# A change to a kernel

A Trainium2 kernel in Tile. Each change is traced through the code before it is run; then its result is given, and at the end why.

## The inputs

From the reference program:

~~~python
D_MODEL = 1024
BATCH = 1
SEQ = 1024
DEPTH = 2
DEC_BATCH = 1
DEC_SEQ = 32
PAST_LEN = 1024
CHUNK = 64
Q_BLOCK = 128
D_MIX = D_MODEL
A_HEADS = 8
A_HALF = 32
A_VDIM = 2 * A_HALF
B_HEADS = 4
B_DIM = 64
B_LEFT_CHUNKS = 8
B_REL_CLIP = 128
C_HEADS = 4
C_NOPE = 64
C_ROPE = 32
C_VDIM = 64
C_Q_LORA = 256
C_KV_LORA = 128
ROPE_THETA = 10000.0
T5_BUCKETS = 32
T5_MAX_DIST = 128
MEM_LEN = 256
M_HEADS = 4
M_DIM = 64
D_FF = 2816
CONV_W = 3
EPS = 1e-6
NEG = -1e30
N_MIX_PRE, N_MIX_POST, N_X_PRE, N_X_POST, N_F_PRE, N_F_POST, N_MEM = 0, 1, 2, 3, 4, 5, 6
N_NORMS = 7
IN_SIZES = (A_HEADS * 2 * A_HALF, A_HEADS * 2 * A_HALF, A_HEADS * A_VDIM,
            B_HEADS * B_DIM, B_HEADS * B_DIM, B_HEADS * B_DIM,
            C_Q_LORA, C_KV_LORA, C_ROPE)
IN_OFFSETS = tuple(int(v) for v in np.cumsum(IN_SIZES)[:-1])
D_IN = sum(IN_SIZES)
kernel_name = 'hybrid_chunk_stream_encoder_step'
~~~

The reference program's inputs, by name, type and shape:

~~~text
x_prompt: float32 [1, 1024, 1024]
x_sample: float32 [1, 32, 1024]
cache_a_k: float32 [2, 1, 1024, 8, 64]
cache_a_v: float32 [2, 1, 1024, 8, 64]
cache_b_k: float32 [2, 1, 512, 4, 64]
cache_b_v: float32 [2, 1, 512, 4, 64]
cache_c_latent: float32 [2, 1, 1024, 128]
cache_c_rope_k: float32 [2, 1, 1024, 32]
cache_mem_k: float32 [2, 1, 256, 4, 64]
cache_mem_v: float32 [2, 1, 256, 4, 64]
state_ffn_conv: float32 [2, 1, 2, 2816]
mem_prompt: float32 [1, 256, 1024]
w_in: float32 [2, 1024, 2720]
w_out: float32 [2, 1024, 1024]
norms: float32 [2, 7, 1024]
diff_lambda: float32 [2, 4, 32]
diff_subln: float32 [2, 64]
t5_bias: float32 [32, 8]
band_rel_bias: float32 [2, 4, 257]
mla_q_norm: float32 [2, 256]
mla_w_uq: float32 [2, 256, 384]
mla_kv_norm: float32 [2, 128]
mla_w_ukv: float32 [2, 128, 512]
w_xq: float32 [2, 1024, 256]
w_mk: float32 [2, 1024, 256]
w_mv: float32 [2, 1024, 256]
w_xo: float32 [2, 256, 1024]
w_gate: float32 [2, 1024, 2816]
w_up: float32 [2, 1024, 2816]
conv_w: float32 [2, 3, 2816]
conv_b: float32 [2, 2816]
w_down: float32 [2, 2816, 1024]
~~~

## The kernel

This version passes the check below. Parts that the changes do not touch are left out, as marked.

~~~python
import math
from collections import deque
from contextlib import ExitStack
import numpy as np
import concourse.bass as bass
import concourse.tile as tile
from concourse import mybir
F32 = mybir.dt.float32
F32R = mybir.dt.float32r
AF = mybir.ActivationFunctionType
ALU = mybir.AluOpType
AX = mybir.AxisListType
DEPTH, S, SD, T = 2, 1024, 32, 1056
KT = 8
FT = 22
MEM = 256
EPS = 1e-6
BIG = 1e30
CH = [(0, 352), (352, 352), (704, 352)]
W = 352
XC = [(i * 264, 264) for i in range(4)]
XW = 264
NQ = S // 128
C_NORM, C_SUB, C_QN, C_KVN, C_CONV, C_STATE = 0, 112, 114, 118, 120, 296
NCST = 384
class Enc:
    pipe = []
    def __init__(self, ctx, tc, io):
        self.tc, self.nc, self.io = tc, tc.nc, io
        self.n = 0
        self.sb = ctx.enter_context(tc.tile_pool(name="sb", bufs=1))
        self.pp = ctx.enter_context(tc.tile_pool(name="pp", bufs=1, space=bass.MemoryType.PSUM))
        self.dr = ctx.enter_context(tc.tile_pool(name="dr", bufs=1, space=bass.MemoryType.DRAM))
    BUFS = dict(X=16, V=4, op=4, vr=1, e0=2, e1=1, s=1, b=1, wr=2, wh=3, wl=3, zn=2, ob=2, st=2, qt=3, sm=8,
                strip=2, sst=1, qb=1, sg=1, kn=2, vn=3, sel=3)
    COLS = dict(X=T, V=T, op=T, vr=T + 2, e0=T + 2, e1=T + 2, s=2 * T, b=4 * T, wr=1024, wh=1024, wl=1024, zn=3 * W, ob=512, st=XW,
                qt=2 * XW, sm=8, strip=256, sst=160, qb=256, sg=256, kn=128, vn=256, sel=128)
    def t(self, tag, dt=F32):
        self.n += 1
        return self.sb.tile([128, self.COLS[tag]], dt, tag=tag, bufs=self.BUFS[tag], name=f"{tag}_{self.n}")
    def const(self, shape, name, dt=F32):
        return self.sb.tile(shape, dt, tag=name, bufs=1, name=name)
    PB = dict(g=2, sc=2, tr=2)
    def ps(self, tag):
        self.n += 1
        cols = 1024 if tag == "sc" else 512
        return self.pp.tile([128, cols], F32, tag=tag, bufs=self.PB[tag], name=f"ps_{tag}_{self.n}")
    def dram(self, shape, name, dt=F32):
        return self.dr.tile(shape, dt, tag=name, bufs=1, name=name)
    def dma(self, out, in_):
        return self.nc.sync.dma_start(out, in_)
    def dma_r(self, out, in_):
        return self.nc.gpsimd.dma_start(out, in_)
    def hi(self, eng, out, in_, scale=None):
        nc = self.nc
        if eng == "act":
            if scale is None:
                nc.scalar.activation(out, in_, AF.Copy)
            else:
                nc.scalar.activation(out, in_, AF.Copy, scale=scale)
        elif eng == "dve":
            if scale is None:
                nc.vector.tensor_copy(out, in_)
            else:
                nc.vector.tensor_scalar(out, in_, scale, None, op0=ALU.mult)
        else:
            nc.gpsimd.tensor_copy(out, in_)
    def lo(self, eng, out, in_, hi, scale=None):
        nc = self.nc
        h = hi.bitcast(F32)
        if scale is not None:
            nc.vector.scalar_tensor_tensor(out, in_, scale, h, op0=ALU.mult, op1=ALU.subtract)
        elif eng == "dve":
            nc.vector.tensor_sub(out, in_, h)
        else:
            nc.gpsimd.tensor_sub(out, in_, h)
    def weights(self, src, n=1024, eng="act", rows=128, dest=None):
        raw = self.t("wr")
        self.dma(raw[:rows, :n], src)
        h, lo = dest or (self.t("wh", F32R), self.t("wl", F32R))
        self.hi(eng, h[:rows, :n], raw[:rows, :n])
        self.lo("pool", lo[:rows, :n], raw[:rows, :n], h[:rows, :n])
        return h, lo
    def mm3(self, out, pairs):
        nc = self.nc
        n = len(pairs)
        for i, (wh, wl, xh, xl) in enumerate(pairs):
            nc.tensor.matmul(out, wh, xh, start=(i == 0), stop=False)
            nc.tensor.matmul(out, wh, xl, start=False, stop=False)
            nc.tensor.matmul(out, wl, xh, start=False, stop=(i == n - 1))
    def ln_exp_set(self):
        nc = self.nc
        return nc.scalar.add_instruction(mybir.InstLoadActFuncSet(name=nc.get_next_instruction_name(), act_func_set_id=6))
    def rstd(self, ps, d, r):
        nc = self.nc
        nc.scalar.activation(r, ps, AF.Ln, bias=self.eps, scale=1.0 / d)
        nc.scalar.activation(r, r, AF.Exp, scale=-0.5)
        return r
    def inv_rms(self, tiles, ones, d, w=W, work=None, r=None):
# ... lines 100 to 113 left out
    def setup(self):
        nc, io = self.nc, self.io
        self.cst = self.const([128, NCST], "cst")
        self.dma(self.cst, io["cst"])
        self.ones = self.const([128, 128], "ones")
        nc.vector.memset(self.ones, 1.0)
        self.small = self.const([128, 8], "small")
        self.eps = self.small[:, 0:1]
        nc.vector.memset(self.eps, EPS)
    def setup_attention(self):
        nc, io = self.nc, self.io
        self.ident = self.const([128, 128], "ident")
        self.dma(self.ident, io["ident"])
        self.bd = self.const([128, 128], "bd")
        self.dma(self.bd, io["bd"])
        self.nlam, self.sub = self.small[:, 1:3], self.small[:, 3:5]
        z = self.t("ob")
        lm = z[:, :256]
        src = io["lam"]
        self.dma(lm, bass.AP(tensor=src.tensor, offset=src.offset, ap=[[0, 128], [1, 256]]))
        l4 = lm.rearrange("p (l a b) -> p l a b", l=DEPTH, a=4)
        pr = z[:, 256:384].rearrange("p (l a b) -> p l a b", l=DEPTH, a=2)
        for a in range(2):
            nc.vector.tensor_mul(pr[:, :, a], l4[:, :, 2 * a], l4[:, :, 2 * a + 1])
        sm = self.t("sm")
        nc.vector.reduce_sum(sm[:, 0:4], pr.rearrange("p l a b -> p (l a) b"), axis=AX.X)
        nc.scalar.activation(sm[:, 0:4], sm[:, 0:4], AF.Exp)
        for l in range(DEPTH):
            li = 0.8 - 0.6 * math.exp(-0.3 * l)
            nc.vector.tensor_sub(self.nlam[:, l : l + 1], sm[:, 2 * l + 1 : 2 * l + 2], sm[:, 2 * l : 2 * l + 1])
            nc.vector.tensor_scalar(self.nlam[:, l : l + 1], self.nlam[:, l : l + 1], li, None, op0=ALU.subtract)
            nc.vector.tensor_scalar(self.sub[:, l : l + 1], self.cst[:, C_SUB + l : C_SUB + l + 1],
                                    1.0 - li, None, op0=ALU.mult)
        t5 = self.t("sm")
        self.dma(t5[:32, :8], io["t5"])
        dsel = self.t("ob")[:32, :384]
        self.dma(dsel, io["dsel"])
        p = self.ps("tr")[:8, :384]
        nc.tensor.matmul(p, t5[:32, :8], dsel, start=True, stop=True)
        va = self.t("ob")[:8, :384]
        nc.vector.tensor_copy(va, p)
        self.stripA = self.make_strip(va, 8, "sA")
    def strip_b(self, l):
        nc = self.nc
        tb, v = self.t("ob"), self.t("ob")[:4, :384]
        self.dma(tb[:4, :257], self.io["band"][l])
        nc.vector.memset(v, 0.0)
        nc.vector.tensor_scalar(v[:, 127:383], tb[:4, 0:256], tb[:4, 0:1], -1.0, op0=ALU.subtract, op1=ALU.mult)
        self.stripB = self.make_strip(v, 4, f"sB{l}")
    def make_strip(self, v, h, name):
        d = self.dram([h, 384], name + "v")
        self.dma(d[:, :], v)
        b = self.dram([h, 128, 384], name)
        s = d[:, :]
        self.dma(b[:, :, :], bass.AP(tensor=s.tensor, offset=s.offset, ap=[[384, h], [0, 128], [1, 384]]))
        return b
    def strip_ap(self, b, h, rows, n, nh=None):
        s = b[:, :, :]
        ap = [[383, rows], [1, n]]
        if nh:
            ap = [[128 * 384, nh]] + ap
        return bass.AP(tensor=s.tensor, offset=s.offset + h * 128 * 384 + 127, ap=ap)
    def strip(self, b, h):
        s = self.t("strip")
        self.dma(s, self.strip_ap(b, h, 128, 256))
        self.nc.gpsimd.memset(s[0:64, 192:256], BIG)
        return s
    def mem_setup(self):
        nc, io = self.nc, self.io
        raw = self.t("s")[:, : KT * MEM]
        self.dma(raw, io["mem"])
        mt = [raw[:, k * MEM : k * MEM + MEM] for k in range(KT)]
        w = self.t("e0")
        rs = self.inv_rms(mt, self.ones, 1024.0, MEM, [w[:, i * MEM : i * MEM + MEM] for i in range(4)])
        yield
        self.mk, self.mv = [], []
        for l in range(DEPTH):
            h = [self.t("V", F32R) for _ in range(2)]
            lo = [self.t("V", F32R) for _ in range(2)]
            mn = []
            for k in range(KT):
                g = self.gain(l, 6, k)
                x = self.t("st")[:, :MEM]
                nc.vector.scalar_tensor_tensor(x, mt[k], g, rs, op0=ALU.mult, op1=ALU.mult)
                sl = slice((k % 4) * MEM, (k % 4 + 1) * MEM)
                self.hi("act", h[k // 4][:, sl], x)
                self.lo("pool", lo[k // 4][:, sl], x, h[k // 4][:, sl])
                mn.append((h[k // 4][:, sl], lo[k // 4][:, sl]))
            dk = self.dram([128, 2, MEM], f"mk{l}")
            dv = self.dram([128, 2, MEM], f"mv{l}")
            for which, name in ((0, "w_mk"), (1, "w_mv")):
                for m in range(2):
                    wh, wl = self.weights(io[name][l, m])
                    p = self.ps("g")[:, :MEM]
                    self.mm3(p, [(wh[:, k * 128 : k * 128 + 128], wl[:, k * 128 : k * 128 + 128]) + mn[k]
                                 for k in range(KT)])
                    z = self.t("zn")
                    raw = z[:, :MEM]
                    nc.scalar.activation(raw, p, AF.Copy)
                    self.dma(io["o_mk" if which == 0 else "o_mv"][l, m], raw)
                    if which == 0:
                        self.dma(dk[:, m, :], raw)
                    else:
                        q = self.ps("tr")
                        for k in range(2):
                            nc.tensor.transpose(q[:, k * 128 : k * 128 + 128], raw[:, k * 128 : k * 128 + 128], self.ident)
                        tok = z[:, W : W + MEM]
                        nc.scalar.activation(tok, q[:, :MEM], AF.Copy)
                        self.dma(dv[:, :, m * 128 : m * 128 + 128], tok.rearrange("p (k c) -> p k c", k=2))
                    yield
            self.mk.append(dk)
            self.mv.append(dv)
    def gain(self, l, which, k):
        c = C_NORM + l * 56 + which * 8 + k
        return self.cst[:, c : c + 1]
    def prenorm(self, xs, l, which, xh, xl, lo=("pool",)):
        nc = self.nc
        r = self.inv_rms(xs, self.ones, 1024.0, XW)
        for k in range(KT):
            a = self.t("st")
            nc.vector.scalar_tensor_tensor(a, xs[k], self.gain(l, which, k), r, op0=ALU.mult, op1=ALU.mult)
            self.hi("act", xh[k], a)
            self.lo(lo[k % len(lo)], xl[k], a, xh[k])
    def prenorm_late(self, xs, l, which, xh, xl, r=None):
        nc = self.nc
        for k in range(KT):
            g = self.gain(l, which, k)
            nc.scalar.activation(xh[k], xs[k], AF.Identity, scale=g)
            nc.vector.scalar_tensor_tensor(xl[k], xs[k], g, xh[k].bitcast(F32), op0=ALU.mult, op1=ALU.subtract)
        return self.inv_rms(xs, self.ones, 1024.0, XW, r=r)
    def new_x(self):
        return [self.t("X", F32R) for _ in range(KT)], [self.t("X", F32R) for _ in range(KT)]
    def chunk_pages(self, tag="X"):
        if tag == "b":
            b = self.t("b", F32R)
            pages = [b[:, i * T : i * T + T] for i in range(4)]
        else:
            pages = [self.t("X", F32R) for _ in range(4)]
        aps = [[pages[2 * x + k // 4][:, (k % 4) * XW : (k % 4 + 1) * XW] for k in range(KT)] for x in range(2)]
        return aps[0], aps[1]
    def residual(self, src, cs):
        out = []
        for k in range(0, KT, 2):
            x = self.t("qt").rearrange("p (k c) -> p k c", k=2)
            self.dma(x, src[k : k + 2, :, cs].rearrange("k p c -> p k c"))
            out += [x[:, 0], x[:, 1]]
        return out
    def postnorm(self, ys, l, which, xs, out, store=None):
        nc = self.nc
        r = self.inv_rms(ys, self.ones, 1024.0, XW)
        for k in range(KT):
            nc.vector.scalar_tensor_tensor(ys[k], ys[k], self.gain(l, which, k), r, op0=ALU.mult, op1=ALU.mult)
            (nc.gpsimd if k % 2 else nc.vector).tensor_add(out[k], ys[k], xs[k])
            if store:
                self.dma(store(k), out[k])
    def z_tile(self, l, mt, evac, cols=128):
        wh, wl = self.weights(self.io["w_in"][l, mt])
        for c0, w in CH:
            cs = slice(c0, c0 + w)
            p = self.ps("g")[:cols, :w]
            self.mm3(p, [(wh[:, k * 128 : k * 128 + cols], wl[:, k * 128 : k * 128 + cols], self.Xh[k][:, cs], self.Xl[k][:, cs])
                         for k in range(KT)])
            evac(p, c0, cs)
            yield
    def store2(self, d, hl, cs):
        self.dma(d[:, :, cs].rearrange("x p c -> p x c").bitcast(F32), hl.bitcast(F32))
    def stack(self, d, hl, order, n, cs):
        for i, x in enumerate(order):
            self.dma(d[:, i, :, cs].bitcast(F32), hl[:, x].bitcast(F32))
    def z_q(self, l, mt, scale, d, n):
        def evac(p, c0, cs):
            z = self.t("zn", F32R).rearrange("p (x c) -> p x c", x=3)
            self.hi("act", z[:, 0], p, scale)
            self.lo("dve", z[:, 1], p, z[:, 0], scale)
            self.stack(d, z, (0, 1, 0) if n == 32 else (0, 1), n, cs)
        yield from self.z_tile(l, mt, evac)
    def out_cols(self, dst, raw, c0, first):
        a = max(first, c0)
        if a < c0 + W:
            self.dma(dst[:, a - first : c0 + W - first], raw[:, a - c0 : W])
    def z_k(self, l, mt, dst, first, d, n):
        nc = self.nc
        def evac(p, c0, cs):
            z = self.t("zn", F32R).rearrange("p (x c) -> p x c", x=3)
            raw = z[:, 2].bitcast(F32)
            nc.scalar.activation(raw, p, AF.Copy)
            self.out_cols(dst, raw, c0, first)
            self.hi("dve", z[:, 0], raw)
            self.lo("pool", z[:, 1], raw, z[:, 0])
            self.stack(d, z, (0, 0, 1), n, cs)
        yield from self.z_tile(l, mt, evac)
    def z_v(self, l, mt, dst, first, vn, pages):
        nc = self.nc
        raw = self.t("vr")[:, :T]
        def evac(p, c0, cs):
            nc.scalar.activation(raw[:, cs], p, AF.Copy)
        yield from self.z_tile(l, mt, evac)
        self.dma(dst, raw[:, first:T])
        q = self.ps("tr")
        nc.tensor.transpose(q[:32, :128], raw[:, S:T], self.ident)
        q3 = q[:32, :128].rearrange("p (h d) -> p h d", h=2)
        nc.scalar.activation(vn, q3, AF.Copy)
        for j in range(2):
            v = self.t("V", F32R)[:, :1024].rearrange("p (k h c) -> p k h c", k=4, h=2)
# ... lines 318 to 321 left out
            q4 = q.rearrange("p (k h d) -> p k h d", k=4, h=2)
            self.hi("act", v[:, :, :, 0:64], q4)
            self.lo("dve", v[:, :, :, 64:128], q4, v[:, :, :, 0:64])
            pages.append(v)
        yield
    def transposes(self, e, kts, e0):
        out = []
        for g in range(0, len(kts), 4):
            q = self.ps("tr")
            for i, (kt, s) in enumerate(kts[g : g + 4]):
                c = (kt - e0) * 128
                self.nc.tensor.transpose(q[:, i * 128 : i * 128 + 128], e[:, c : c + 128], self.ident)
            out.append(q)
        return out
    def split_banks(self, banks, kts, aT, half):
        for q, g in zip(banks, range(0, len(kts), 4)):
            s0, n = kts[g][1], len(kts[g : g + 4])
            q3 = q[:, : n * 128].rearrange("p (k c) -> p k c", k=n)
            oh = aT[:, 0, s0 : s0 + n, half * 128 : half * 128 + 128]
            ol = aT[:, 1, s0 : s0 + n, half * 128 : half * 128 + 128]
            self.hi("act", oh, q3)
            self.lo("dve", ol, q3, oh)
    def push(self, stages):
        self.pipe.append([0, stages])
        self.step()
    def step(self):
        todo = []
        for u in self.pipe:
            todo += [(place, f) for age, place, f in u[1] if age == u[0]]
            u[0] += 1
        self.pipe = [u for u in self.pipe if any(age >= u[0] for age, _, _ in u[1])]
        for _, f in sorted(todo, key=lambda x: x[0]):
            f()
    def flush(self):
        while self.pipe:
            self.step()
    def finish_unit(self, t, e, P, box, kts, slots, k0, spans, v, tag, out):
        banks = []
        def turn():
            banks.extend(self.transposes(e(), kts, k0))
        def split():
            if t % 2 == 0:
                box.append(self.aT_tile(slots))
            self.split_banks(banks, kts, box[0], t % 2)
        def product():
            a = self.pv_sum(self.pv(v, box[0], spans, tag), slice(0, 64))
            self.dma(out, a)
        return turn, split, product
    def aT_tile(self, n):
        k = 4 if n <= 4 else 8
        a = self.t("s" if n <= 4 else "b", F32R)
        return a[:, : 512 * k].rearrange("p (x k c) -> p x k c", x=2, k=k)
    PORDER = (2, 0, 3, 1)
    def pv(self, v, aT, spans, tag="tr"):
        nc = self.nc
        p = self.ps(tag)[:, :256]
        n = len(spans)
        for i, (kt, s, a, b) in enumerate(spans):
            nc.tensor.matmul(p[:, a:b], v(kt), aT[:, 0, s, a:b], start=(i == 0), stop=False)
            nc.tensor.matmul(p[:, a:b], v(kt), aT[:, 1, s, a:b], start=False, stop=(i == n - 1))
        return p
    def pv_sum(self, p, rows):
        nc = self.nc
        z = self.t("ob")
        tmp = z[0:64, 0:256]
        a = z[rows, 256:512]
        nc.scalar.activation(tmp, p[64:128, :256], AF.Copy)
        nc.vector.tensor_add(a, p[0:64, :256], tmp)
        return a
    def o_split(self, p, hpos, oh, ol, cs):
        r = slice(64 * hpos, 64 * hpos + 64)
        a = self.pv_sum(p, r)
        self.hi("act", oh[r, cs], a)
        self.lo("pool", ol[r, cs], a, oh[r, cs])
    def softmax_tail(self, sc, n, m, e, z):
        self.nc.scalar.activation(e[:, :n], sc, AF.Exp, bias=m, scale=-1.0, accum_out=z)
    def attn_a(self, l, p, qd, kd, pages, od):
        nc = self.nc
        for h2 in range(2):
            h = 2 * p + h2
            head = {}
            for P in self.PORDER:
                box, tiles = [], {}
                spans = [(k, k, 0, 256) for k in range(2 * P + 1)] + [(2 * P + 1, 2 * P + 1, 128, 256)]
                def load(P=P, tiles=tiles, h=h, h2=h2, head=head):
                    if not head:
                        head["strip"] = self.strip(self.stripA, h)
                        for c in range(2):
                            k = head[c] = self.t("op", F32R)
                            self.dma_r(k[:96, :S], kd[2 * h2 + c, :, :, :S].rearrange("x d c -> (x d) c"))
                    qt = tiles["q"] = self.t("qt", F32R)[:, :512].rearrange("p (c q) -> p c q", c=2)
                    self.dma_r(qt[:96], qd[2 * h2 : 2 * h2 + 2, :, :, P * 256 : P * 256 + 256].rearrange("c x d q -> (x d) c q"))
                for t in (2 * P, 2 * P + 1):
# ... lines 415 to 417 left out
                    for cs in ((1, 0),) if n <= 512 else ((1,), (0,)):
# ... lines 419 to 440 left out
                        def weights(n=n, cs=cs, w=w):
                            sm, sc = w["sm"], w.pop("sc")
                            for c in cs:
                                e = w[c] = self.t("e%d" % c)
                                self.softmax_tail(sc[c], n, sm[:, c : c + 1], e, sm[:, 2 + c : 3 + c])
                                nc.vector.reciprocal(sm[:, 2 + c : 3 + c], sm[:, 2 + c : 3 + c])
                                if c:
                                    nc.gpsimd.tensor_scalar(e[:, :n], e[:, :n], sm[:, 3:4], self.nlam[:, l : l + 1],
                                                            op0=ALU.mult, op1=ALU.mult)
                        def combine(n=n, w=w):
                            nc.vector.scalar_tensor_tensor(w[0][:, :n], w[0][:, :n], w["sm"][:, 2:3], w[1][:, :n],
                                                           op0=ALU.mult, op1=ALU.add)
                        stages = [(2, 5, scores), (3, 1, weights)]
                        if t % 2 == 0 and 1 in cs:
                            stages.append((0, 6, load))
                        if 0 in cs:
                            turn, split, product = self.finish_unit(
# ... lines 458 to 461 left out
                            if t % 2:
                                stages.append((6, 4, product))
                        self.push(stages)
                        yield
    def attn_one(self, t, n, k0, get, qkmm, mask, finish, load):
# ... lines 467 to 484 left out
        def weights():
            sm = w["sm"]
            self.e_tags.rotate(-1)
            e = w["e"] = self.t(self.e_tags[0])
            self.softmax_tail(w.pop("sc"), n, sm[:, 0:1], e, sm[:, 1:2])
            nc.vector.reciprocal(sm[:, 1:2], sm[:, 1:2])
            nc.gpsimd.tensor_scalar(e[:, :n], e[:, :n], sm[:, 1:2], 1.0, op0=ALU.mult, op1=ALU.mult)
        turn, split, product = finish(lambda: w["e"])
        stages = [(2, 5, scores), (3, 1, weights), (self.TURN, 0, turn), (self.TURN, 3, split)]
        if t % 2 == 0:
            stages.append((0, 6, load))
        else:
            stages.append((self.TURN + 1, 4, product))
        self.push(stages)
    TURN = 5
    def attn_b(self, l, p, qd, kd, pages, od):
        nc = self.nc
        for h2 in range(2):
            h = 2 * p + h2
            head = {}
            for P in self.PORDER:
                base = max(0, 2 * P - 4)
                tiles, box = {}, []
                def load(P=P, tiles=tiles, h=h, h2=h2, head=head):
                    if not head:
                        head["strip"] = self.strip(self.stripB, h)
                        kh, kl = head["k"] = [self.t("op", F32R) for _ in range(2)]
                        self.dma_r(kh[:, :S], kd[h2, 0:2, :, :S].rearrange("x d c -> (x d) c"))
                        self.dma_r(kl[:64, :S], kd[h2, 2, :, :S])
                    q = tiles["q"] = self.t("qt", F32R)
                    self.dma_r(q[:, :256], qd[h2, :, :, P * 256 : P * 256 + 256].rearrange("x d c -> (x d) c"))
                lo2 = max(0, 2 * P - 3)
                spans = [(k, k - base, 0, 256) for k in range(lo2, 2 * P + 1)]
                if lo2 > base:
                    spans.append((base, 0, 0, 128))
                spans.append((2 * P + 1, 2 * P + 1 - base, 128, 256))
                for t in (2 * P, 2 * P + 1):
                    def qkmm(out, a, b, t=t, tiles=tiles, head=head):
                        kh, kl = head["k"]
                        qs = tiles["q"][:, (t % 2) * 128 : (t % 2) * 128 + 128]
                        nc.tensor.matmul(out, qs, kh[:, a:b], start=True, stop=False)
                        nc.tensor.matmul(out, qs[:64], kl[:64, a:b], start=False, stop=True)
                    def mask(sc, n, t=t):
                        if t >= 4:
                            nc.vector.memset(sc[64:128, 0:64], BIG)
                    k0 = max(0, t - 4)
                    def finish(e, t=t, P=P, box=box, k0=k0, base=base, spans=spans, h2=h2):
                        return self.finish_unit(
                            t, e, P, box, [(k, k - base) for k in range(k0, t + 1)], 2 * P + 2 - base, k0, spans,
                            lambda kt: pages[kt // 4][:, kt % 4, h2, :], "g",
                            od[64 * h2 : 64 * h2 + 64, P * 256 : P * 256 + 256])
# ... lines 536 to 540 left out
        def mask(sc, n):
            nc.vector.memset(sc[0:64, n - 64 : n], BIG)
        for P in self.PORDER:
            tiles, box = {}, []
            def load(P=P, tiles=tiles):
                if not head:
                    k = head["k"] = [self.t("op", F32R) for _ in range(2)]
                    for r in range(2):
                        self.dma_r(k[r][:96, :S], kd[r, h, :, :S])
                q = tiles["q"] = self.t("qt", F32R)[:, :512].rearrange("p (x q) -> p x q", x=2)
                self.dma_r(q[:96], qd[:, h, :, P * 256 : P * 256 + 256].rearrange("x d c -> d x c"))
            spans = [(kt, kt, 0, 256) for kt in range(2 * P + 1)] + [(2 * P + 1, 2 * P + 1, 128, 256)]
            for t in (2 * P, 2 * P + 1):
                def qkmm(out, a, b, t=t, tiles=tiles):
                    q, k = tiles["q"], head["k"]
                    qs = slice((t % 2) * 128, (t % 2) * 128 + 128)
                    nc.tensor.matmul(out, q[:96, 0, qs], k[0][:96, a:b], start=True, stop=False)
                    nc.tensor.matmul(out, q[:96, 0, qs], k[1][:96, a:b], start=False, stop=False)
                    nc.tensor.matmul(out, q[:96, 1, qs], k[0][:96, a:b], start=False, stop=True)
                def finish(e, t=t, P=P, box=box, spans=spans):
                    return self.finish_unit(
                        t, e, P, box, [(k, k) for k in range(t + 1)], 2 * P + 2, 0, spans,
                        lambda kt: pages[kt // 2][:, kt % 2, h, :], "g",
                        od[64 * (h % 2) : 64 * (h % 2) + 64, P * 256 : P * 256 + 256])
                self.attn_one(t, (t + 1) * 128, 0, lambda: head, qkmm, mask, finish, load)
                yield
    def sample_soft(self, Sg, n, pair=None):
        nc = self.nc
        sm = self.t("sm")
        nc.vector.tensor_reduce(sm[:, 0:1], Sg[:, :n], axis=AX.X, op=ALU.min)
        nc.scalar.activation(Sg[:, :n], Sg[:, :n], AF.Exp, bias=sm[:, 0:1], scale=-1.0, accum_out=sm[:, 1:2])
        nc.vector.reciprocal(sm[:, 1:2], sm[:, 1:2])
        d = self.t("sel")
        if pair is None:
            nc.vector.tensor_scalar(d, self.ident, sm[:, 1:2], None, op0=ALU.mult)
            return d
        nc.vector.tensor_scalar(d[0:64, :64], self.ident[0:64, 0:64], sm[0:64, 1:2], None, op0=ALU.mult)
        nc.vector.tensor_scalar(d[64:128, :64], self.ident[64:128, 64:128], sm[64:128, 1:2], pair[64:128],
                                op0=ALU.mult, op1=ALU.mult)
        return d[:, :64]
    def sample_scores(self, Sg, w, mms, c0, strip, n):
        nc = self.nc
        p = self.ps("g")[:, :w]
        for i, (a, b) in enumerate(mms):
            nc.tensor.matmul(p, a, b, start=(i == 0), stop=(i == len(mms) - 1))
        b0 = n - 160 if strip is not None else n
        cut = min(max(b0 - c0, 0), w)
        if cut > 0:
            nc.scalar.activation(Sg[:, c0 : c0 + cut], p[:, :cut], AF.Copy)
        if cut < w:
            s0 = c0 + cut - b0
            nc.vector.tensor_add(Sg[:, c0 + cut : c0 + w], p[:, cut:w], strip[:, s0 : s0 + w - cut])
# ... lines 593 to 611 left out
    def sample_pv(self, parts, nh):
        nc = self.nc
        p = self.ps("tr")
        for i, (a, v) in enumerate(parts):
            for h in range(nh):
                hs = slice(h * 32, h * 32 + 32)
                nc.tensor.matmul(p[0:64, hs], v(h), a[:, hs], start=(i + h == 0), stop=(i == len(parts) - 1 and h == nh - 1))
        p4 = p[0:64, : nh * 32].rearrange("p (m h q) -> p m h q", h=2, q=32)
        o = self.t("sel")[:, : nh * 16].rearrange("p (m q) -> p m q", q=32)
        nc.scalar.activation(o[0:64], p4[:, :, 0], AF.Copy)
        nc.vector.tensor_copy(o[64:128], p4[:, :, 1])
        return o
    def raw(self, src, rows=128, n=1024, tag="wl"):
        t = self.t(tag)[:rows, :n]
        self.dma(t, src)
        return t
    def sample_a(self, l, p, qd, kd, vn, od):
        nc, io = self.nc, self.io
        k = self.raw(io["cak"][l, p])
        qb = self.t("qb")[:, :128]
# ... lines 632 to 635 left out
        sst = self.t("sst")
# ... lines 637 to 659 left out
        yield
    def qb_heads(self, hi, lo):
        qb = self.t("qb")[:, :256].rearrange("p (m c) -> p m c", m=2)
        self.nc.gpsimd.memset(qb, 0.0)
        for h in range(4):
            r = slice(64 * (h % 2), 64 * (h % 2) + 64)
            self.nc.gpsimd.tensor_add(qb[r, h // 2, 32 * h : 32 * h + 32], hi(h // 2)[r], lo(h // 2)[r])
        return qb
# ... lines 668 to 675 left out
        sst = self.t("sst")
        self.dma(sst, self.strip_ap(self.stripB, 0, 32, 160, nh=4))
        yield
        qb = self.qb_heads(lambda m: sg[:, 0, m, 0], lambda m: sg[:, 0, m, 1])
# ... lines 680 to 707 left out
        qb = self.qb_heads(lambda m: sg[:, m, 0], lambda m: sg[:, m, 1])
# ... lines 709 to 752 left out
    def z_cq(self, l, cq):
        nc = self.nc
        for m in range(2):
            def evac(p, c0, cs, m=m):
                raw = self.t("zn")[:, :W]
                nc.scalar.activation(raw, p, AF.Copy)
                self.dma(cq[m, :, cs], raw)
            yield from self.z_tile(l, 18 + m, evac)
    def z_ckv(self, l, lat, kcd):
        nc, io = self.nc, self.io
        def evac_kv(p, c0, cs):
            z = self.t("zn")
            w = [z[:, i * W : i * W + W] for i in range(3)]
            raw = w[0]
            nc.scalar.activation(raw, p, AF.Copy)
            r = self.inv_rms([raw], self.ones, 128.0, work=w[1:])
            nc.vector.scalar_tensor_tensor(raw, raw, self.cst[:, C_KVN + l : C_KVN + l + 1], r, op0=ALU.mult, op1=ALU.mult)
            self.dma(io["o_lat"][l, :, cs], raw)
            self.dma(lat[:, cs], raw)
# ... lines 772 to 786 left out
        yield from self.z_tile(l, 21, evac_pe, cols=64)
    def c_prep(self, l, lat, kcd, out):
        nc, io = self.nc, self.io
        raw = self.t("X")
# ... lines 791 to 810 left out
        wh, wl = self.weights(io["w_uq"][l])
        qd = self.dram([2, 4, 96, T], f"cqd{l}", F32R)
        scale = -(96.0 ** -0.5)
        def load(c0, w):
            cs = slice(c0, c0 + w)
            rt = self.t("X")[:, :W]
            self.dma(rt, io["rope"][:, cs])
            xp = self.t("X")[:, :T].rearrange("p (x c) -> p x c", x=3)
            self.dma(xp[:, 0:2], cq[:, :, cs].rearrange("m p c -> p m c"))
            return [xp[:, m] for m in range(2)], rt
# ... lines 821 to 867 left out
    def proj_chunk(self, ws, xs, c0, w, evac, tags=("g",)):
        cs = slice(c0, c0 + w)
        for m in range(KT):
            ms = slice(m * 128, m * 128 + 128)
            p = self.ps(tags[m % len(tags)])[:, :w]
            self.mm3(p, [(wh[:, ms], wl[:, ms], xh[:, cs], xl[:, cs]) for (wh, wl), (xh, xl) in zip(ws, xs)])
            evac(m, p)
    def accumulate(self, y, first, cs):
        nc = self.nc
        def evac(m, p):
            if first:
                nc.scalar.activation(y[m][:, cs], p, AF.Copy)
            else:
                nc.vector.tensor_add(y[m][:, cs], y[m][:, cs], p)
        return evac
    def proj_group(self, wsrc, xs, y, first, chunks=CH, tags=("g", "tr")):
        ws = [self.weights(s) for s in wsrc]
        for c0, w in chunks:
            self.proj_chunk(ws, xs, c0, w, self.accumulate(y, first, slice(c0, c0 + w)), tags)
    def new_y(self):
        return [self.t("V" if m < 4 else "op") for m in range(KT)]
    @staticmethod
    def seq(*gens):
        for g in gens:
            yield from g
    @staticmethod
    def both(*gens):
        live = list(gens)
        while live:
            for g in list(live):
                try:
                    next(g)
                except StopIteration:
                    live.remove(g)
                else:
                    yield
    @staticmethod
    def merge(main, n, fill, steps, rest=False):
        done = 0
        for i, _ in enumerate(main):
            while done < (i + 1) * steps // n:
                next(fill, None)
                done += 1
        if rest:
            for _ in fill:
                pass
    def mix(self, l):
# ... lines 915 to 920 left out
        def a_qk(p):
            yield from self.z_q(l, 3 * p, sa, zA[p][0], 32)
            yield from self.z_k(l, 3 * p + 1, io["o_ak"][l, p], 0, zA[p][1], 32)
        def a_v(p):
            yield from self.z_v(l, 3 * p + 2, io["o_av"][l, p], 0, vnA[32 * p : 32 * p + 32, 0:2], zA[p][2])
        def b_qk(p):
            yield from self.z_q(l, 12 + 3 * p, sb_, zB[p][0], 64)
            yield from self.z_k(l, 13 + 3 * p, io["o_bk"][l, p], 512, zB[p][1], 64)
        def b_v(p):
            yield from self.z_v(l, 14 + 3 * p, io["o_bv"][l, p], 512, vnB[0:32, 2 * p : 2 * p + 2], zB[p][2])
        def attn_a(p):
            qd, kd, pages = zA[p]
            return self.attn_a(l, p, qd, kd, pages, od[p])
        def sample_a(p):
            qd, kd, _ = zA[p]
            yield from self.sample_a(l, p, qd, kd, vnA[32 * p : 32 * p + 32, 0:2], od[p])
        O = {}
        def outputs(p, tag="X"):
# ... lines 939 to 943 left out
            for c0, w in CH:
                cs = slice(c0, c0 + w)
                if p < 4:
                    r = self.inv_rms([a[:, cs]], self.bd, 64.0)
                    nc.vector.scalar_tensor_tensor(a[:, cs], a[:, cs], self.sub[:, l : l + 1], r, op0=ALU.mult, op1=ALU.mult)
                self.hi("act", oh[:, cs], a[:, cs])
                self.lo("pool", ol[:, cs], a[:, cs], oh[:, cs])
                yield
        cp, cqs = [], []
        cq = self.dram([2, 128, T], f"cq{l}")
        lat = self.dram([128, T], f"lat{l}")
        kcd = self.dram([2, 4, 96, T], f"kc{l}", F32R)
        first = [self.z_q(l, 0, sa, zA[0][0], 32), self.z_k(l, 1, io["o_ak"][l, 0], 0, zA[0][1], 32), a_v(0)]
        self.pending(first)
        for z in first:
            for _ in z:
                pass
        def attn_b(g):
            return self.attn_b(l, g, zB[g][0], zB[g][1], zB[g][2], od[4 + g])
# ... lines 963 to 979 left out
        def attn_c():
            for h in range(4):
                yield from self.attn_c(l, h, qd, kcd, pages, od[6 + h // 2])
# ... lines 983 to 989 left out
        for _ in outputs(5, "e0"):
# ... lines 991 to 997 left out
    def cross(self, l, y, O):
        nc, io = self.nc, self.io
        scale = -(64.0 ** -0.5)
        wo = [self.weights(io["w_out"][l, k]) for k in (6, 7)]
        page = self.t("s", F32R)
# ... lines 1003 to 1008 left out
        vr = vr.rearrange("p (k h c) -> p k h c", k=2, h=4)
        self.hi("act", v[:, :, :, 0:64], vr)
        self.lo("pool", v[:, :, :, 64:128], vr, v[:, :, :, 0:64])
        xn, q, Ox, F = {}, [], [], {}
        def cols(c):
            return slice(c * XW, c * XW + XW)
        def chunk(c):
            return [t[:, cols(c)] for t in y]
        def a_mm(c):
            self.proj_chunk(wo, O, c * XW, XW, self.accumulate(y, False, cols(c)))
        def a_post(c):
            ys = chunk(c)
            self.postnorm(ys, l, 1, self.residual(self.xcur, cols(c)), ys)
        def a_pre(c):
            xh, xl = self.chunk_pages()
            xn[c] = (xh, xl, self.prenorm_late(chunk(c), l, 2, xh, xl))
        def b(c):
            if not q:
                q.extend(([self.t("X", F32R) for _ in range(2)], [self.t("X", F32R) for _ in range(2)]))
            xh, xl, r = xn.pop(c)
            for m in range(2):
                wh, wl = wq[m]
                p = self.ps("g")[:, :XW]
                self.mm3(p, [(wh[:, k * 128 : k * 128 + 128], wl[:, k * 128 : k * 128 + 128], xh[k], xl[k]) for k in range(KT)])
                a = self.t("st")
                nc.vector.scalar_tensor_tensor(a, p, scale, r, op0=ALU.mult, op1=ALU.mult)
                self.hi("act", q[0][m][:, cols(c)], a)
                self.lo("pool", q[1][m][:, cols(c)], a, q[0][m][:, cols(c)])
        def c_att(P):
            if not Ox:
# ... lines 1039 to 1041 left out
            for t in (2 * P, 2 * P + 1):
# ... lines 1043 to 1054 left out
                for h in range(4):
                    hs = slice(h * 256, h * 256 + 256)
                    nc.scalar.activation(e[:, hs], sc[:, hs], AF.Exp, bias=sm[:, h : h + 1], scale=-1.0,
                                         accum_out=sm[:, 4 + h : 5 + h])
                nc.vector.reciprocal(sm[:, 4:8], sm[:, 4:8])
                for h in range(4):
                    hs = slice(h * 256, h * 256 + 256)
                    nc.gpsimd.tensor_scalar(e[:, hs], e[:, hs], sm[:, 4 + h : 5 + h], 1.0, op0=ALU.mult, op1=ALU.mult)
                yield
                kts = [(i, i) for i in range(8)]
# ... lines 1065 to 1073 left out
        def d_mm(c):
            if not y2:
                y2["w"] = [self.weights(io["w_xo"][l, k]) for k in range(2)]
            s = self.t("s").rearrange("p (k c) -> p k c", k=KT)
            y2[c] = [s[:, k] for k in range(KT)]
            def evac(m, p):
                nc.scalar.activation(y2[c][m], p, AF.Copy)
            self.proj_chunk(y2["w"], [(Ox[0][m], Ox[1][m]) for m in range(2)], c * XW, XW, evac)
        x2 = self.dram([KT, 128, T], f"x2_{l}")
        def d_post(c):
            ys = chunk(c)
            self.postnorm(y2.pop(c), l, 3, ys, ys, lambda k: x2[k, :, cols(c)])
        def d_pre(c):
            if not F:
                F["r"] = self.t("zn")
            F[c] = self.chunk_pages("b" if c == 3 else "X")
            self.prenorm_late(chunk(c), l, 4, *F[c], r=F["r"][:, cols(c)])
        def run(*steps):
            for f, c in steps:
                f(c)
                yield
        def weave(g, h):
            live = [g, h]
            while live:
                for x in list(live):
                    if next(x, self) is self:
                        live.remove(x)
        for _ in run((a_mm, 0), (a_mm, 1), (a_post, 0), (a_pre, 0), (a_mm, 2), (a_post, 1), (b, 0), (a_pre, 1)):
# ... lines 1102 to 1107 left out
    def sample_x(self, l, qh, ql, Oh, Ol):
# ... lines 1109 to 1111 left out
        qb = self.qb_heads(*[lambda m, q=q: q[m][:, S:T].bitcast(F32) for q in (qh, ql)])
# ... lines 1113 to 1117 left out
        aT, _ = self.sample_pt(Sg, 2, d, 128, new=False, tag="ob")
        yield
        o = self.sample_pv([(aT[i], lambda h, i=i: v[:, i * 256 + h * 64 : i * 256 + h * 64 + 64]) for i in range(2)], 4)
        for m in range(2):
            self.hi("act", Oh[m][:, S:T], o[:, m])
            self.lo("pool", Ol[m][:, S:T], o[:, m], Oh[m][:, S:T])
    def ffn(self, l, F, xres, d_mm, d_post, d_pre):
        nc, io = self.nc, self.io
        G = 2
# ... lines 1127 to 1130 left out
        def conv_col(f, j):
            c = C_CONV + (l * FT + f) * 4 + j
            return self.cst[:, c : c + 1]
        def unit(w, c, p):
            wh, wl = w
            xh, xl = F[c]
            self.mm3(p, [(wh[:, k * 128 : k * 128 + 128], wl[:, k * 128 : k * 128 + 128], xh[k], xl[k]) for k in range(KT)])
# ... lines 1138 to 1152 left out
        def conv(f):
# ... lines 1154 to 1157 left out
            for a, b, o in ((0, S, 0), (S, T, 2)):
                nc.scalar.activation(cv[:, a:b], gp[:, a + o : b + o], AF.Identity, bias=conv_col(f, 3), scale=conv_col(f, 2))
            for tap in (1, 0):
                d = 2 - tap
                for a, b, o in ((d, S, 0), (S, T, 2)):
                    nc.vector.scalar_tensor_tensor(cv[:, a:b], gp[:, a + o - d : b + o - d], conv_col(f, tap), cv[:, a:b],
                                                   op0=ALU.mult, op1=ALU.add)
            silu = nc.scalar.activation(cv, cv, AF.Silu)
            if f == FT - 1:
# ... lines 1167 to 1170 left out
        def up_unit(f, c):
            if c == 0:
                wts["u", f] = self.weights(io["w_up"][l, f])
            if c % 2 == 0:
                up[f, c // 2] = self.ps("sc")
            unit(wts["u", f], c, up[f, c // 2][:, (c % 2) * 512 :][:, :XW])
        def hidden(f):
# ... lines 1178 to 1185 left out
            for c in range(2):
                p = up[f, c].rearrange("p (b c) -> p b c", b=2)[:, :, :XW]
                nc.vector.tensor_mul(cv[:, c], cv[:, c], p)
            self.hi("act", hh, gate[f])
            self.lo("pool", hl, gate[f], hh)
            hs[f] = (hh, hl)
        y = None
        def down(g):
            nonlocal y
            if g == 0:
                y = self.new_y()
            self.proj_group([io["w_down"][l, f] for f in range(g * G, g * G + G)],
                            [hs[f] for f in range(g * G, g * G + G)], y, g == 0)
        def seq(*steps):
            for f, a in steps:
                f(*a)
# ... lines 1202 to 1213 left out
                for c in range(4):
                    up_unit(f, c)
            hidden(f)
        ws = [self.weights(io["w_down"][l, f]) for f in range(FT - G, FT)]
        if not last:
            self.Xh, self.Xl = self.new_x()
        def mm(c):
            cs = slice(c * XW, c * XW + XW)
            self.proj_chunk(ws, [hs[f] for f in range(FT - G, FT)], c * XW, XW, self.accumulate(y, False, cs), ("g", "tr"))
        def post(c):
            cs = slice(c * XW, c * XW + XW)
            ys = [t[:, cs] for t in y]
            self.postnorm(ys, l, 5, self.residual(xres, cs), ys, lambda k: x3[k, :, cs])
            if not last:
                self.prenorm(ys, l + 1, 0, [t[:, cs] for t in self.Xh], [t[:, cs] for t in self.Xl])
        seq((mm, (0,)), (mm, (1,)), (post, (0,)), (mm, (2,)), (post, (1,)), (mm, (3,)), (post, (2,)))
        self.xcur = x3
        def pending(first=()):
            for i in range(2):
                for z in first:
                    next(z)
            post(3)
            self.dma(io["o_conv"][l], convo)
        self.pending = pending
    def run(self):
        nc, io = self.nc, self.io
        self.ln_exp_set()
        self.setup()
        self.xcur = io["x"]
        self.Xh, self.Xl = self.new_x()
        xb = self.t("b").rearrange("p (k c) -> p k c", k=4)
        xs = [xb[:, k] for k in range(4)] + [self.t("op") for _ in range(4)]
        def load(c):
            cs = slice(c * XW, c * XW + XW)
            self.dma(xb[:, :, cs], io["x"][0:4, :, cs].rearrange("k p c -> p k c"))
            for k in range(4, KT):
                self.dma(xs[k][:, cs], io["x"][k, :, cs])
        def norm(c):
            cs = slice(c * XW, c * XW + XW)
            self.prenorm([x[:, cs] for x in xs], 0, 0, [t[:, cs] for t in self.Xh], [t[:, cs] for t in self.Xl], ("pool", "dve"))
        for c in range(4):
            load(c)
        norm(0)
        norm(1)
        def pending(first):
            for z in first:
                next(z)
            norm(2)
            self.setup_attention()
            for z in first:
                next(z)
            norm(3)
            mem = self.mem_setup()
            next(mem)
            for z in first:
                next(z)
                for _ in range(2):
                    next(mem)
            for _ in mem:
                pass
        self.pending = pending
        for l in range(DEPTH):
            self.cross(l, *self.mix(l))
        self.pending()
def body(tc, io):
    with ExitStack() as ctx:
        Enc(ctx, tc, io).run()
def _bucket(rel):
    n = np.abs(rel)
    nf = np.maximum(n, 1).astype(np.float32)
    large = 8 + (np.log(nf / np.float32(8)) / np.float32(math.log(16)) * np.float32(8)).astype(np.int32)
    large = np.minimum(large, 15)
    return np.where(rel > 0, 16, 0) + np.where(n < 8, n, large)
def _inputs(i):
    f = np.float32
    i = {k: np.asarray(v) for k, v in i.items()}
    L = DEPTH
    def cols(w):
        n = w.shape[2] // 128
        return w.reshape(L, KT, 128, n, 128).transpose(0, 3, 2, 1, 4).reshape(L, n, 128, 1024)
    a = {}
    x = np.concatenate([i["x_prompt"][0], i["x_sample"][0]], axis=0)
    a["x"] = x.T.reshape(KT, 128, T)
    a["mem"] = i["mem_prompt"][0].T.reshape(KT, 128, MEM).transpose(1, 0, 2).reshape(128, KT * MEM)
    wi = i["w_in"]
    tiles = []
    for p in range(4):
        tiles += [wi[:, :, p * 128 : p * 128 + 128], wi[:, :, 512 + p * 128 : 640 + p * 128],
                  wi[:, :, 1024 + p * 128 : 1152 + p * 128]]
    for p in range(2):
        tiles += [wi[:, :, 1536 + p * 128 : 1664 + p * 128], wi[:, :, 1792 + p * 128 : 1920 + p * 128],
                  wi[:, :, 2048 + p * 128 : 2176 + p * 128]]
    tiles += [wi[:, :, 2304:2432], wi[:, :, 2432:2560], wi[:, :, 2560:2688]]
    pe = wi[:, :, 2688:2720]
    sw = np.concatenate([pe[:, :, 16:], pe[:, :, :16]], axis=2)
    tiles += [np.concatenate([pe, sw, pe, sw], axis=2)]
    a["w_in"] = cols(np.concatenate(tiles, axis=2))
    a["w_out"] = i["w_out"].reshape(L, KT, 128, 1024)
    a["w_xo"] = i["w_xo"].reshape(L, 2, 128, 1024)
    a["w_down"] = i["w_down"].reshape(L, FT, 128, 1024)
    for n in ("w_xq", "w_mk", "w_mv", "w_gate", "w_up"):
        a[n] = cols(i[n])
    uq = i["mla_w_uq"].reshape(L, 2, 128, 4, 96)
# ... lines 1317 to 1329 left out
    a["ckpe"] = i["cache_c_rope_k"][:, 0].transpose(0, 2, 1)
    a["cmk"] = i["cache_mem_k"][:, 0].reshape(L, MEM, 2, 128).transpose(0, 3, 2, 1).reshape(L, 128, 512)
    a["cmv"] = i["cache_mem_v"][:, 0].reshape(L, 2, 128, 256).transpose(0, 2, 1, 3).reshape(L, 128, 512)
    c = np.zeros((128, NCST), f)
# ... lines 1334 to 1357 left out
_OUTS = {
# ... lines 1359 to 1364 left out
    "o_pe": (DEPTH, 32, T),
    "o_mk": (DEPTH, 2, 128, MEM),
    "o_mv": (DEPTH, 2, 128, MEM),
    "o_conv": (DEPTH, 128, FT, 4),
}
def _outputs(r):
    L = DEPTH
    def tok(a, lo, hi, *shape):
        b = a.reshape(L, -1, a.shape[-1])[:, :, lo:hi].transpose(0, 2, 1)
        return np.ascontiguousarray(b.reshape((L, 1, hi - lo) + shape))
    y = r["o_y"].reshape(1024, T).T
    conv = r["o_conv"].transpose(0, 3, 2, 1).reshape(L, 1, 4, FT * 128)
    A, B, M = (8, 64), (4, 64), (4, 64)
    return (
# ... lines 1379 to 1381 left out
        tok(r["o_lat"], 0, S, 128), tok(r["o_pe"], 0, S, 32),
        tok(r["o_mk"], 0, MEM, *M), tok(r["o_mv"], 0, MEM, *M),
        np.ascontiguousarray(conv[:, :, 0:2]),
        tok(r["o_ak"], S, T, *A), tok(r["o_av"], S, T, *A),
# ... lines 1386 to 1389 left out
def _build(nc, arrays):
    io = {}
    for k, v in arrays.items():
        io[k] = nc.dram_tensor("i_" + k, v.shape, F32, kind="ExternalInput").ap()
    for k, s in _OUTS.items():
        io[k] = nc.dram_tensor(k, s, F32, kind="ExternalOutput").ap()
    with tile.TileContext(nc) as tc:
        body(tc, io)
def kernel(**inputs):
    import concourse.bacc as _bacc
    from concourse.bass_utils import run_bass_kernel_spmd as _run
    arrays = _inputs(inputs)
    nc = _bacc.Bacc("TRN2", target_bir_lowering=False, num_devices=1)
    _build(nc, arrays)
    r = _run(nc, [{"i_" + k: v for k, v in arrays.items()}], core_ids=[0])
    return _outputs(r.results[0])
~~~

## The check

Each version is built for the chip and then run in the instruction-level simulator with its race detector on. The run must end, and the outputs must be finite and agree with the reference within bounds. A version can fail by a data race, a semaphore race, a deadlock, NaN or inf, wrong values, a read of memory that it has not written, or a refusal by the build. The simulator fills memory that was never written with NaN and refuses most reads of bytes that still belong to an earlier tile. Tile gives a tile its slot at its first write; tiles of one tag take their slots in the order in which the code first writes them, while other ready work may be reordered; a deadlock over slots is found when the kernel is built.

## Change 1, to the kernel above

~~~diff
--- before.py
+++ after.py
@@ -193,12 +193,12 @@
             mn = []
             for k in range(KT):
                 g = self.gain(l, 6, k)
-                x = self.t("st")[:, :MEM]
-                nc.vector.scalar_tensor_tensor(x, mt[k], g, rs, op0=ALU.mult, op1=ALU.mult)
                 sl = slice((k % 4) * MEM, (k % 4 + 1) * MEM)
-                self.hi("act", h[k // 4][:, sl], x)
-                self.lo("pool", lo[k // 4][:, sl], x, h[k // 4][:, sl])
-                mn.append((h[k // 4][:, sl], lo[k // 4][:, sl]))
+                a, b = h[k // 4][:, sl], lo[k // 4][:, sl]
+                nc.scalar.activation(a, mt[k], AF.Identity, scale=g)
+                nc.vector.scalar_tensor_tensor(b, mt[k], g, a.bitcast(F32), op0=ALU.mult, op1=ALU.subtract)
+                mn.append((a, b))
+            yield
             dk = self.dram([128, 2, MEM], f"mk{l}")
             dv = self.dram([128, 2, MEM], f"mv{l}")
             for which, name in ((0, "w_mk"), (1, "w_mv")):
@@ -209,7 +209,7 @@
                                  for k in range(KT)])
                     z = self.t("zn")
                     raw = z[:, :MEM]
-                    nc.scalar.activation(raw, p, AF.Copy)
+                    nc.vector.tensor_mul(raw, p, rs)
                     self.dma(io["o_mk" if which == 0 else "o_mv"][l, m], raw)
                     if which == 0:
                         self.dma(dk[:, m, :], raw)
@@ -1256,19 +1256,19 @@
         norm(0)
         norm(1)
         def pending(first):
-            for z in first:
+            q, k, v = first
+            mem = self.mem_setup()
+            next(q)
+            norm(2)
+            next(k)
+            self.setup_attention()
+            next(mem)
+            next(mem)
+            next(q)
+            norm(3)
+            for z in (k, q, k, v, v, v):
                 next(z)
-            norm(2)
-            self.setup_attention()
-            for z in first:
-                next(z)
-            norm(3)
-            mem = self.mem_setup()
-            next(mem)
-            for z in first:
-                next(z)
-                for _ in range(2):
-                    next(mem)
+                next(mem)
             for _ in mem:
                 pass
         self.pending = pending
~~~

### Trace

1. The hunks in order.
   - Hunk 1 (`mem_setup`, the `mn` loop): the `st` scratch tile `x` goes. `scalar.activation(..., AF.Identity, scale=g)` writes `a` (tag V, F32R) straight from `mt[k]`. `vector.scalar_tensor_tensor` writes `b`, and a `yield` follows the loop.
   - Hunk 2: the PSUM evacuation of the K and V products moves from a scalar copy to `nc.vector.tensor_mul(raw, p, rs)`, from PSUM tag g into tag zn.
   - Hunk 3 (`pending` in `run`): the interleaving of `q, k, v`, `norm(2)`, `norm(3)`, `setup_attention` and `mem` is rewritten. Tags wr, wh, wl, V, zn, e0, s, g and tr are affected by order only.

2. Values of hunk 1 with hunk 2. Before, the operand was x = mt·g·rs, split into hi and lo, and p = W·x. Now the operand is mt·g, and the output column is multiplied by `rs`.
   - Does `rs` depend on the contraction row? `rs` comes from `inv_rms(mt, self.ones, 1024.0, MEM, ...)`. The matmul against all-ones sums over partitions and gives every output partition the same value, so `rs` varies only by token column.
   - `p` has output feature on partitions and token on its 256 columns, because `mn[k]` is the moving operand. Hence W·(mt·g·rs) = (W·(mt·g))·rs, column by column.
   - The factor is applied once per product, for K and V alike, because the `tensor_mul` stands before the `if which == 0`. The output DMA, the scratch `dk` and the transposes all read `raw` after the scaling.
   - The hi/lo split stays complete: `b` = mt·g − a, with `a` the rounded value as written.

3. Legality of the new instructions.
   - `activation(a, mt[k], AF.Identity, scale=g)`: SBUF in, SBUF F32R out, and a per-partition [128,1] `g` from `cst`. The Trainium skill's ScalarE page gives scale as an immediate or a per-partition pointer and lists cheap functions such as identity as filler in every table set, so no missing-function result arises.
   - `scalar_tensor_tensor(b, mt[k], g, a.bitcast(F32), ...)`: two SBUF tensors and a pointer scalar, all starting at partition 0. The quadrant hang on VectorE therefore cannot apply.
   - `tensor_mul(raw, p, rs)`: the Trainium skill's PSUM page allows one PSUM tensor input per VectorE instruction. `p` is the one in PSUM. Could `rs` be a second? `inv_rms` is left out, but `rstd` reads `ps` and writes a separate `r` through two activations and returns `r`. The caller hands in four SBUF slices of the e0 tile as work, and `z_ckv` likewise uses the result as an ordinary tensor. The printed lines point to SBUF. The shapes are [128,256] for all three.

4. Names. `raw` is first the s tile and is rebound to the zn slice inside the loop. Does layer 1 then read the wrong memory? `mt` is a list of views built before the loop, and hunk 1 reads `mt[k]`, not `raw`. `a`, `b`, `h`, `lo` and `p` are not read under another meaning. In `pending`, `q, k, v = first` unpacks the three-element list built in `mix`; `k` there is a generator and no other use of that name exists in the function.

5. Generator counts; a bare `next` past the end would raise.
   - `z_q` and `z_k` yield once per entry of `CH`: three. `q`: the two direct calls plus one in `(k, q, k, v, v, v)` make three. `k`: one direct plus two make three.
   - `v`: three calls. `z_v` yields three chunks and then one more after its tail, so the tail is left for the `for _ in z` loop in `mix`.
   - `mem` now yields 1 + 2·(1+4) = 11 times. It is advanced 2 + 6 = 8 times, then drained. No StopIteration escapes.

6. Normalised columns before use. `norm(c)` writes columns 264c to 264c+263 of `Xh` and `Xl`; chunks are 0–351, 352–703 and 704–1055.
   - First `next(q)` follows `norm(0)` and `norm(1)`, which cover 0–527: enough. `next(k)` chunk 0: enough.
   - Second `next(q)` reads 352–703 after `norm(2)`, which covers up to 791: enough.
   - `norm(3)` precedes everything else, so `k` chunk 1, `q` chunk 2 and all of `v` find their columns written.

7. Other values that must come first. `self.ident` is written in `setup_attention`. Its readers in `mem` are the transposes for `which == 1`; the first of those runs in the loop's third trip, after `setup_attention`. `z_v`'s transposes run later still. `self.eps` and `cst` come from `setup`.

8. Weight slots: wh=3, wl=3. A generator holds its pair over three chunks, so could a `mem` pair find no slot?
   - After `q` and `k` start: two held. The two direct `mem` steps take none: `inv_rms`, then the layer 0 `mn` loop, which stops at the new `yield`.
   - Trip 1: `k` chunk 1, `mem` w_mk m=0 takes the third pair and finishes its product before yielding.
   - Trip 2: `q` ends and frees one; `mem` m=1 fits. Trip 3: `k` ends; `mem` w_mv m=0.
   - Trip 4: `v` takes one; `mem` w_mv m=1. Trip 5: `mem` runs the layer 1 `mn` loop, no weights. Trip 6: `v` chunk 2, `mem` w_mk again.
   - At most three pairs are live, and each pair's releasing readers precede the next writer in code order. The earlier order held three generators at once; this one holds fewer.

9. V slots: 4. Layer 0 takes all four with `h` and `lo`; layer 1 takes four again in trip 5, after all four layer 0 products in trips 1–4 were issued. Does any V tile intervene that waits for a later reader? `z_v` allocates its `pages` from V only after its third yield, in `mix`, after `mem` is drained. That leaves no cycle.

10. Lifetime of `rs`, the longest new one. Its last reader was the layer 1 `mn` loop; now it is the last `tensor_mul` of layer 1. Tag e0 has two slots, and the printed later users of e0 are the attention units, created after `pending` returns. `norm(3)` now runs while `mem` holds an e0 tile; which tag `inv_rms` takes without `work` is not printed. One e0 slot would still be free, and even if `rs` sat in a zn tile, one zn slot would remain for the single-tile users `z_q`, `z_k` and `mem`, each of which finishes with its tile before the next in code order. Nothing in the printed lines forms a wait ring.

11. Ordering and removed waits. The dropped `st` tile took only its own waits with it. `b` reads `a` across ScalarE to VectorE, a tracked tile dependency; the s tile's release now follows the activation and the VectorE read of layer 1. The g bank is freed by the VectorE read instead of a ScalarE one, with PE's next write to that slot ordered behind it by Tile's release.

12. Weighing. The algebra, generator counts, column coverage and slot counts all close on printed lines. The riskiest new access is the late read of `rs` in `nc.vector.tensor_mul(raw, p, rs)`; it is closed by `w = self.t("e0")`, a tile that stays held until its last reader. What remains open is the body of `inv_rms` during `norm(3)`. The forecast is a pass.

Verdict before the run: it passes the check (chance of passing: 88 in 100).

### Result

The version passed the check.

## Why change 1 passed

A near version deadlocked:

~~~text
DeadlockException: Deadlock detected!
Tile qb_1001_5742 (needed by I-5743, InstMemset from kernel.py::632) is waiting for a slot of tag 'qb' of pool 'sb' (bufs=1); all of that tag's slots are held by qb_927_5433.
Tile wh_97_592 (needed by I-594, InstActivation from kernel.py::58) is waiting for a slot of tag 'wh' of pool 'sb' (bufs=3); all of that tag's slots are held by wh_45_242, wh_60_331, wh_75_422.
Tile V_124_854 (needed by I-858, InstActivation from kernel.py::198) is waiting for a slot of tag 'V' of pool 'sb' (bufs=4); all of that tag's slots are held by V_78_452, V_79_453, V_80_454, V_81_455.
[cut]
~~~

From that version to this one:

~~~diff
--- before.py
+++ after.py
@@ -1257,20 +1257,17 @@
         norm(1)
         def pending(first):
+            q, k, v = first
             mem = self.mem_setup()
-            next(first[0])
+            next(q)
             norm(2)
-            next(first[1])
+            next(k)
             self.setup_attention()
             next(mem)
-            next(first[2])
             next(mem)
-            next(first[0])
+            next(q)
             norm(3)
-            next(first[1])
-            next(mem)
-            next(first[2])
-            for z in first:
+            for z in (k, q, k, v, v, v):
+                next(z)
                 next(mem)
-                next(z)
             for _ in mem:
                 pass
~~~

The place likeliest to break is tag `wh` with three slots. `z_tile` takes one weight pair per generator and uses it over three chunks, and `mem_setup` needs another pair for each product.

In the near version `next(first[2])` ran before the first `mem` product. `q`, `k` and `v` then held all three slots, and each still had at least one chunk to emit. The message shows this: `wh_97_592` waits on `wh_45_242`, `wh_60_331` and `wh_75_422`. Those pairs are freed only by third-chunk matmuls written later. Those need tag `g` tiles whose first write comes, in code order, after the blocked product's tile; that ring is likely, as the message names no `g` tile. `V_124_854` waiting on the four layer 0 V tiles fits as a consequence, since their readers are the blocked products. The `qb` line is likely one too.

`for z in (k, q, k, v, v, v):` with `next(z)` before `next(mem)` keeps it right. Product 1 finds `q` and `k` holding two slots, `q` ends in trip 2, `k` in trip 3, and `v` starts only in trip 4. The old order also had three generators open, but its third `next(z)` on `q` emitted the last chunk of `q` before the first product.

The deciding rule is first writes of one tag in code order, stated in the check.

On a chip. No chip run of this version is shown, and a pass in the simulator leaves that open.

The trace in hindsight. Step 8 decided it. Recounted: pairs held are `q`, `k`, `mem` in trip 1, then `k` and `mem` in trip 2, `mem` alone in trip 3, and `v` and `mem` in trip 4. `mem` yields 11 times and is advanced 8. No step's conclusion is false, but step 10's list of the printed later users of `e0` omits `outputs(5, "e0")`, which also runs after `pending` returns. Step 8 does not spell out the ring through tag `g`. Steps 3, 10 and 12 rest on the left-out `inv_rms`: the page holding `rs` is not printed, so step 12's closing by `w = self.t("e0")` is a guess, and it names that read as riskiest although the near version broke on `wh`. The pass settles the simulator's view of `rs` across `norm(3)`; it does not show which tile holds it.

To carry over. When generators that each keep a weight tile over several yields are re-interleaved, count at every new weight load how many still have readers to emit later in code, against that tag's slots.
